# A change to a kernel

A Trainium2 kernel in raw Bass. Each change is traced through the code before it is run; then its result is given, and at the end why.

## The inputs

From the reference program:

~~~python
D_MODEL = 1024
BATCH = 1
SEQ = 256
DEPTH = 2
CHUNK = 64
Q_BLOCK = 128
N_A_LAYERS = DEPTH // 2
N_B_LAYERS = DEPTH - N_A_LAYERS
SSM_GROUP = 16
SSM_GROUPS = D_MODEL // SSM_GROUP
SSM_STATE = 64
DT_MIN = 0.001
DT_MAX = 0.1
N_HEADS = 16
QK_NOPE_DIM = 64
QK_ROPE_DIM = 32
V_HEAD_DIM = 64
Q_LORA_RANK = 256
KV_LORA_RANK = 256
ROPE_THETA = 10000.0
ATTN_SCALE = 1.0 / math.sqrt(QK_NOPE_DIM + QK_ROPE_DIM)
D_FF = ((8 * D_MODEL + 3 * 256 - 1) // (3 * 256)) * 256
EPS = 1e-6
DEPTH_2 = 1
N_META = 16
BLOCK_Q = 128
META_PAD = BLOCK_Q - N_META
ATTN_HEADS = 8
HEAD_DIM = 64
ATTN_WIDTH = ATTN_HEADS * HEAD_DIM
CONV_GROUPS = 8
CONV_WIDTH = 512
CONV_K = 3
D_FF_2 = 2816
NORM_EPS = 1e-6
IN_SPLITS = (ATTN_WIDTH, ATTN_WIDTH, ATTN_WIDTH, ATTN_HEADS,
             CONV_WIDTH, CONV_WIDTH, CONV_WIDTH, D_MODEL, D_MODEL)
IN_COLS = ATTN_WIDTH * 3 + ATTN_HEADS + CONV_WIDTH * 3 + D_MODEL * 2
_drawn_inputs = setup_inputs
def setup_inputs(seed=0):
    out = dict(first_inputs(seed))
    for name, value in second_inputs(seed + 1).items():
        if name != "x":
            out[name + "_2"] = value
    return out
def setup_inputs(seed=0):
    import zlib
    import numpy as np
    out = dict(_drawn_inputs(seed))
    spreads = {}
    factors = {'norm1_g': 8.0,
     'norm2_g': 4.294,
     's5_lam_re': 200.0,
     's5_log_dt': 2.708,
     's5_b_re': 3.537,
     's5_b_im': 3.44,
     's5_c_re': 3.438,
     's5_c_im': 3.49,
     's5_b_glu': 8.0,
     'kv_ada_b': 6.524,
     'kv_norm_g': 8.0,
     'kv_a_norm_g': 8.0,
     'k_nope_norm_g': 8.0,
     'k_rope_norm_g': 8.0,
     'mla_q_norm_g': 8.0,
     'mla_q_nope_norm_g': 8.0,
     'mla_q_rope_norm_g': 8.0,
     'b_forget_2': 95.088,
     'g_ffn2_post_2': 16.714,
     'meta_tokens_2': 6.545,
     'g_ffn1_pre_2': 8.0,
     'g_ffn1_post_2': 8.0,
     'g_mix_pre_2': 4.634,
     'g_mix_post_2': 7.512,
     'g_ffn2_pre_2': 3.071}
    for name, (base, spread) in spreads.items():
        noise = np.random.default_rng([zlib.crc32(name.encode()), seed]).standard_normal(out[name].shape)
        drawn = base * np.exp(spread * noise) if base else spread * noise
        out[name] = __import__('jax').numpy.asarray(drawn.astype(out[name].dtype))
    for name, factor in factors.items():
        out[name] = (out[name] * factor).astype(out[name].dtype)
    return out
~~~

## The kernel

This version passes the check below. Parts that the changes do not touch are left out, as marked.

~~~python
import math
import numpy as np
import concourse.bass as bass
from concourse import mybir
from contextlib import ExitStack
D = 1024
SEQ = 256
NMETA = 16
TALL = SEQ + NMETA
F = 2816
P = 128
KT = D // P
# ... lines 13 to 17 left out
GROUPS, GCH, NST = 64, 16, 64
# ... lines 19 to 91 left out
def build(nc, A, out):
    fp32, i32, f32r = mybir.dt.float32, mybir.dt.int32, mybir.dt.float32r
    ALU, ACT, AX = mybir.AluOpType, mybir.ActivationFunctionType, mybir.AxisListType
    MUL, ADD, SUB = ALU.mult, ALU.add, ALU.subtract
    ctx = ExitStack()
    with ctx:
# ... lines 98 to 106 left out
        MOD = sb("MOD", [P, 112])
        GS = sb("GS", [P, 5, KT])
# ... lines 109 to 119 left out
        HH = sb("HH", [P, KT, TALL], f32r)
# ... lines 121 to 125 left out
        PARTS = sb("PARTS", [P, ARENA_F], f32r)
        PS = ctx.enter_context(nc.psum_tensor("PS", [P, 8, 512], fp32))
# ... lines 128 to 143 left out
        HL, at = arena(at, KT, TALL, area=PARTS)
# ... lines 145 to 152 left out
        BDK = [None] + [arena(a, 2 * PAIRS * 32)[0] for a in (KW_AT, KW_AT + 2 * KT * P, LAYER_AT)]
# ... lines 154 to 162 left out
        BPOW, _ = arena(at - 4 * 512, 4, PAIRS, GCH)
# ... lines 164 to 175 left out
        BD = SQ[:, :, :].rearrange("p a b -> p (a b)")[:, 0:2 * PAIRS * 32].rearrange("p (i k c) -> p i k c", i=2, c=32)
# ... lines 177 to 196 left out
        WKN, _ = arena(at, 2, HEADS1 * NOPE)
# ... lines 198 to 262 left out
        AT = {}
# ... lines 264 to 267 left out
        def stream_ffn(label, gate, g0, up, u0, down):
# ... lines 269 to 271 left out
            FFN[label] = (gate, g0, up, u0, down)
# ... lines 273 to 278 left out
        stream("glu", w_view("s5_w_glu", 0), (0, KT), 0, D, 256)
# ... lines 280 to 302 left out
        for _label, _n in (("glu", 4), ("wo", 4), ("q2", 21), ("attn_br", 2), ("conv_br", 2), ("w_out", 4)):
# ... lines 304 to 319 left out
        names = """unit_done rope_used v_proj uq_packed kv_packed const_loaded x_loaded meta_loaded vrow_zero vrow_loaded c_loaded s5_loaded b_loaded cm_loaded pos_loaded bf_loaded
# ... lines 321 to 323 left out
            ada_used bu_ready prod_ready v_ready y_ready gelu_ready sig_ready
            silu_ready hid_ready kv_sq kv_stat kv_std kv_norm kr_rot kr_done hp_proj hp_sq hp_stat hp_ln hp_raw hp_std hp_scaled hp_rot hp_done
            v_copied hk_scaled hk_ready s_ready smax_ready exp_ready prob_ready pt_ready pt_copied o_ready o_copied
            rope_sin rope_ang meta_ready qk_copied v2_copied f_act meta_sum f_ready fb_ready fq_ready fb_copied fq_copied
            ada_acc ada_turn gelu_hi w_hi w_lo norm_hi hid_hi hid_lo o_hi post_scaled rope_cos mix_sum mix_hi conv_raw conv_hi o2_hi s2_ready s2_sb s2_max s2_exp s2_prob pt2_ready pt2_copied o2_ready o2_copied
            c_copied u_ready conv_ready gate_ready mix_ready mix_part out_copied stored
            gate_scaled up_read shift_hi rc_ready rc_copied f_scaled gat_scaled yg_ready xo_ready xo_copied yo_ready row_std
            dve_step act_step pool_step""".split()
        ada_loaded = [sem(f"ada_loaded{h}") for h in range(3)]
        S = {n: sem(n) for n in names}
        R_INIT, R_GLU, R_FFN0, R_WO, R_FFN1, R_Y2, R_X2, R_YM, R_XM, R_Y3, R_X3 = range(11)
        NORM_IN = [R_INIT, R_GLU, R_FFN0, R_WO, R_FFN1, R_Y2, R_X2, R_YM, R_XM, R_Y3]
        STAT_BANK = [5, 4, 0, 7, 7, 0, 7, 4, 7, 4]
        N_TOK = [SEQ] * 4 + [TALL] * 3 + [SEQ] * 3
        FFN_TOK = [SEQ, SEQ, TALL, SEQ]
        FFNS = ["ffn0", "ffn1", "ffn2", "ffn3"]
        FFN_H = [1, 3, 4, 6]
        FFN_OUT = [R_FFN0, R_FFN1, R_Y2, R_Y3]
        MT = FT // 2
        ADA_SHIFT1, ADA_SCALE1, ADA_GATE1, ADA_SHIFT2, ADA_SCALE2, ADA_GATE2 = range(0, 48, 8)
        KV_SHIFT, KV_SCALE = 96, 104
        SCALED = {0: 0, 2: 1}
        FFN_NORM = [1, 3, 4, 8]
        SUMMED = [1, 3, 4, 6, 8]
        IN_PARTS = {1: 0, 3: 1, 4: 2, 6: 3, 8: 4}
        PART_BANK = (4, 5)
        DOWN0_BANK = (2, 3, 6, 7)
        SIDE0_BANK = (0, 2, 6)
        S_BANK = (0, 1)
        OUT_BANK = (0, 1, 2, 3, 5, 6, 7, 0)
        ADA_LAST = ADA_FRONT + len(ADA_FFN0)
        ADA_LATE = len(ADA_MLA) - 2
        def sides(f, j, p):
            if f == 0:
                return [PS[:, SIDE0_BANK[(2 * j + side) % 3]:SIDE0_BANK[(2 * j + side) % 3] + 2, :] for side in range(2)]
            return [PS[:, 4 * p + 2 * side:4 * p + 2 * side + 2, :] for side in range(2)]
        def ada_unit(s):
            if s < ADA_FRONT:
                return 2 * s
            n = 2 * (s - ADA_LAST)
            return AT["ada_gap"] + n if n < 4 else AT["ada_late"] + n - 4
        KEYS = ((NMETA, P), (NMETA + P, P), (0, NMETA))
        def x_of(n):
            if n in (5, 7, 9):
                return YB[:, :, 0:N_TOK[n]]
            return X[:, :, TALL - N_TOK[n]:TALL]
        HP_LAST = {1: 1, 5: 2}
        HP_COUNT = {s: s + 1 - sum(t < s for t in HP_LAST) for s in range(10)}
        HP_GAIN = ["mla_q_rope_norm_g"] * 2 + ["mla_q_nope_norm_g"] * 4 + ["k_nope_norm_g"] * 4
        HP_ORDER = [0, 1, 2, 3, 4, 6, 5, 7, 8, 9]
        V_BANK = (6, 7, 4, 5)
        T_COARSE, T_FINE = (v.unsqueeze(1).broadcast_to([P, PAIRS, 8]) for v in
# ... lines 376 to 380 left out
        def _(sp):
            def take(u, dst, src, iteration=None, per=4):
# ... lines 383 to 385 left out
                sp.dma_start(dst, src).then_inc(w_loaded[u % SLOTS], 16)
# ... lines 387 to 422 left out
        def _(pool):
# ... lines 424 to 433 left out
            for name, rows in VROWS:
                src = A[name]
                flat = src.rearrange(" ".join("abc"[:len(src.shape)]) + " -> (" + " ".join("abc"[:len(src.shape)]) + ")") \
                    if len(src.shape) > 1 else src
# ... lines 438 to 440 left out
            for name, n in HEAD_GAINS:
                src = A[name] if len(A[name].shape) == 2 else A[name].unsqueeze(0)
                c = src.shape[1]
                at = VAT[name] % P
                pool.dma_start(VROW[at:at + 1, 1, 0:n * c].rearrange("p (n c) -> p n c", n=n),
                             src.unsqueeze(1).broadcast_to([1, n, c])).then_inc(S["vrow_loaded"], 16)
# ... lines 447 to 464 left out
        def _(act):
# ... lines 466 to 479 left out
            def std(n):
                T = N_TOK[n]
# ... lines 482 to 486 left out
            def gained(n, gains, m0, m1):
                x, T = x_of(n), N_TOK[n]
                for m in range(m0, m1):
                    act.wait_ge(S["res_ready"], KT * NORM_IN[n] + m + 1)
                    nc.scalar.activation(HH[:, m, 0:T], x[:, m, :], ACT.Copy, scale=gains[:, m:m + 1]).then_inc(S["norm_hi"], 1)
            def squared(n, m0, m1):
                x, T = x_of(n), N_TOK[n]
                for m in range(m0, m1):
                    act.wait_ge(S["res_ready"], KT * NORM_IN[n] + m + 1)
                    nc.scalar.activation(SQ[:, m, 0:T], x[:, m, :], ACT.Square).then_inc(S["norm_sq"], 1)
            def gains(name):
                return VEC[:, VAT[name]:VAT[name] + KT]
            def shift(n, col):
                for m in range(KT):
                    act.wait_ge(S["norm_scaled"], KT * SCALED[n] + m + 1)
                    nc.scalar.activation(H[:, m, 0:SEQ], H[:, m, 0:SEQ], ACT.Identity,
                                         bias=MOD[:, col + m:col + m + 1]).then_inc(S["h_ready"], 1)
            def high(n, col=None):
                T = N_TOK[n]
                for m in range(KT):
                    act.wait_ge(S["norm_scaled"], KT * SCALED[n] + m + 1)
                    if col is None:
                        ins = nc.scalar.copy(HH[:, m, 0:T], SQ[:, m, 0:T])
                    else:
                        ins = nc.scalar.activation(HH[:, m, 0:T], SQ[:, m, 0:T], ACT.Identity,
                                                   bias=MOD[:, col + m:col + m + 1])
                    ins.then_inc(S["norm_hi"], 1)
            def w_high(u, i=None, at=None):
# ... lines 515 to 517 left out
                nc.scalar.copy(WH[:, u % SLOTS, 0:w], RING[:, u % SLOTS, 0:w]).then_inc(S["w_hi"], 1)
# ... lines 519 to 521 left out
            def silu_ffn(f):
                T, u0, base = FFN_TOK[f], AT[FFNS[f]], MT * f
                def pair(j, p, q, i=None):
# ... lines 525 to 531 left out
                    w_high(u0 + 2 * q + 4, i)
                    act.wait_ge(S["hid_ready"], j + (base + 1))
                    nc.scalar.copy(HIDHP[:, j, :, 0:T], SG[:, p, :, 0:T]).then_inc(S["hid_hi"], 1)
                    w_high(u0 + 2 * q + 5, i)
                if f == 0:
                    for j in range(MT):
                        pair(j, j % 2, j)
                    for d in range(4, 16):
                        w_high(u0 + 2 * MT + d)
# ... lines 541 to 548 left out
                for d in range(4, 16):
                    w_high(u0 + 2 * MT + d)
                    if f == 1 and d in (6, 10, 14):
                        m = (d - 6) // 2
                        gained(4, gains("g_ffn1_pre_2"), m, m + 2)
                        squared(4, m, m + 2)
                    if f == 3 and d == 10:
                        for b in range(4):
                            act.wait_ge(S["xo_ready"], b + 1)
                            nc.scalar.copy(OUTT[:, b // 2, (b % 2) * 512:(b % 2) * 512 + 512], PS[:, b, :]).then_inc(S["xo_copied"], 1)
                    if f == 3 and d in (6, 10, 14):
                        m = (d - 6) // 2
                        squared(9, m, m + 2)
# ... lines 562 to 566 left out
            nc.scalar.activation(LROW[0:PAIRS, 2, :].rearrange("p (g n) -> p g n", g=2),
                                 LROW[0:PAIRS, 3, 0:2].unsqueeze(2).broadcast_to([PAIRS, 2, NST]), ACT.Exp).then_inc(S["lrow_act"], 1)
# ... lines 569 to 572 left out
            for b in range(2):
                act.wait_ge(S["xt_ready"], b + 1)
                nc.scalar.copy(X[:, 2 * b:2 * b + 2, NMETA:], PS[:, b, :].rearrange("p (m t) -> p m t", m=2)).then_inc(S["res_ready"], 2)
# ... lines 576 to 579 left out
            for b in range(2, 4):
                act.wait_ge(S["xt_ready"], b + 1)
                nc.scalar.copy(X[:, 2 * b:2 * b + 2, NMETA:], PS[:, b, :].rearrange("p (m t) -> p m t", m=2)).then_inc(S["res_ready"], 2)
# ... lines 583 to 588 left out
            def row_copy(s):
# ... lines 590 to 592 left out
                nc.scalar.copy(ROWS[:, s % 2, :], PS[:, 4 if s < ADA_FRONT else 7, :]).then_inc(S["row_copied"], 1)
            def rows_copy():
                act.wait_ge(S["unit_done"], ada_unit(ADA_FRONT - 1) + 2)
                nc.scalar.copy(ROWS[:, 0, :], PS[:, 4, :]).then_inc(S["row_copied"], ADA_FRONT - ADA_FIRST)
            def meta_copy():
                act.wait_ge(S["meta_ready"], 1)
                nc.scalar.copy(X[:, :, 0:NMETA], PS[:, 6, 0:KT * NMETA].rearrange("p (m t) -> p m t", m=KT)).then_inc(S["meta_used"], 1)
            def c_compact():
                act.wait_ge(S["ct_ready"], 1)
                for i, sign in enumerate((1.0, -1.0)):
                    for g in range(2):
                        rows = slice(64 * g, 64 * g + 64)
                        src = PS[rows, 2 * i:2 * i + 2, :].rearrange("p b (q g c) -> p (b q) g c", g=2, c=GCH)[:, :, g, :]
                        ins = nc.scalar.activation(CRE[rows, i, :, :], src, ACT.Copy, scale=sign)
                ins.then_inc(S["ct_used"], 1)
            def b_blocks(k):
# ... lines 609 to 611 left out
                for i in range(2):
                    if k == 0:
                        src, dst = BRAW[:, i, :, :], BD[:, i, :, :]
                    else:
                        act.wait_ge(S["b_pow"], 2 * k + i - 1)
                        src, dst = BPOW[:, 2 * (k % 2) + i, :, :], BDK[k].rearrange("p (i k c) -> p i k c", i=2, c=32)[:, i, :, :]
                    for g in range(2):
                        ins = nc.scalar.activation(dst[:, :, g * GCH:(g + 1) * GCH], src, ACT.Copy, scale=half[g])
# ... lines 620 to 627 left out
            def bt_out(k):
                for i in range(2):
                    act.wait_ge(S["bt_ready"], 2 * k + i + 1)
                    src = PS[:, 2 * i:2 * i + 2, :].rearrange("p b (k n) -> p (b k) n", n=P)
                    nc.scalar.copy(BT4[k][i], src).then_inc(S["bt_used"], 1)
            def k_out():
                act.wait_ge(S["kw_laid"], 2)
                for b in range(2):
                    act.wait_ge(S["k_ready"], b + 1)
                    for q in range(4):
                        rows = slice(32 * q, 32 * q + 32)
                        ins = nc.scalar.copy(KWD[rows, 4 * b:4 * b + 4, 1:, rows], KTAPS[rows, 4 * b:4 * b + 4, :, :])
                    ins.then_inc(S["k_used"], 1)
            def gelu(kt):
# ... lines 642 to 644 left out
                nc.scalar.copy(HH[:, kt, 0:SEQ], SQ[:, kt, 0:SEQ]).then_inc(S["gelu_hi"], 1)
# ... lines 646 to 661 left out
            act.wait_ge(S["ada_used"], 1)
            shift(0, ADA_SHIFT1)
            act.wait_ge(S["turn_cos"], 1)
            nc.scalar.activation(by_pair(SIN), by_pair(SIN), ACT.Sin, scale=2 * PI_IN)
            nc.scalar.activation(by_pair(COS), by_pair(COS), ACT.Sin, scale=-TWO_PI, bias=hpi).then_inc(S["turn_sin"], 1)
            c_blocks(0)
            c_blocks(1)
            act.wait_ge(S["ct_exp"], 2)
            nc.scalar.activation(RMUL[:, :, 1:], R4[:, 0, :].unsqueeze(2).broadcast_to([P, PAIRS, NCH - 1]), ACT.Copy)
            nc.scalar.activation(RMUL[:, :, 0:1], R4[:, 0, :].unsqueeze(2), ACT.Copy, scale=0.0).then_inc(S["r_ready"], 1)
            c_blocks(2)
            c_blocks(3)
            k_out()
            act.wait_ge(S["bu_ready"], KT)
            for kt in range(KT):
                gelu(kt)
                if kt in (1, 2):
                    w_highs("glu", kt - 1)
                if kt == 4:
                    rows_copy()
            w_highs("glu", 2, 3)
            for c in range(4):
# ... lines 684 to 701 stand in the diff
            squares(2)
            std(2)
            act.dma_start(POSI[:, :], A["positions"].broadcast_to([P, SEQ])).then_inc(S["pos_loaded"], 16)
            for m in range(KT):
                act.wait_ge(S["hk_scaled"], m + 1)
                nc.scalar.activation(HK[:, m, :], HK[:, m, :], ACT.Identity, bias=MOD[:, KV_SHIFT + m:KV_SHIFT + m + 1])\
                    .then_inc(S["hk_ready"], 1)
            shift(2, 48 + ADA_SHIFT1)
            act.wait_ge(S["rope_ang"], 1)
            nc.scalar.activation(SINQ[:, :], POSF[:, 0, :], ACT.Sin)
            nc.scalar.activation(COSQ[:, :], POSF[:, 1, :], ACT.Sin, scale=-1.0, bias=hpi)\
                .then_inc(S["rope_sin"], 1)
            act.wait_ge(S["unit_done"], AT["kva"] + 1)
            nc.scalar.preload_act_table_set("natural_log_exp_and_others")
            for b in range(3):
                rows = P if b < 2 else ROPE
                nc.scalar.activation(SQ[0:rows, b, 0:SEQ], PS[0:rows, b, 0:SEQ], ACT.Square).then_inc(S["kv_sq"], 1)
            act.wait_ge(S["unit_done"], AT["dq"] + 1)
            for b in range(3, 5):
                nc.scalar.activation(SQ[:, b, 0:SEQ], PS[:, b, 0:SEQ], ACT.Square).then_inc(S["kv_sq"], 1)
            act.wait_ge(S["kv_stat"], 1)
# ... lines 723 to 744 left out
            for n in range(4):
# ... lines 746 to 749 left out
                nc.scalar.copy(VT[:, n % 2, n // 2 * 512:(n // 2 + 1) * 512], PS[:, V_BANK[n], :]).then_inc(S["v_copied"], 1)
            for h in range(HEADS1 + 4):
# ... lines 752 to 760 left out
                if 2 <= h <= HEADS1 + 1:
# ... lines 762 to 765 left out
                    nc.scalar.copy(PT1[:, g % 4, :], PS[:, 2 + g % 2, 0:3 * P]).then_inc(S["pt_copied"], 1)
                if h == 11:
                    act.wait_ge(S["unit_done"], AT["ada_late"] + 2 * ADA_LATE)
                    act.wait_ge(S["ada_cols"], ADA_LAST + 2)
                    nc.scalar.copy(ROWS[:, 0, :], PS[:, 7, :]).then_inc(S["row_copied"], 1)
                if h >= 5 and h % 2 == 1:
                    k = (h - 5) // 2
                    act.wait_ge(S["o_ready"], k + 1)
                    nc.scalar.copy(OAH[:, k, :], PS[:, 4 + k % 2, 0:SEQ]).then_inc(S["o_hi"], 1)
                    if k >= 4:
                        w_highs("wo", k - 4)
            act.wait_ge(S["ada_used"], 3)
            nc.scalar.copy(HH[:, :, SEQ:SEQ + 2], MOD[:, 48 + ADA_SHIFT2:56 + ADA_SHIFT2].unsqueeze(2).broadcast_to([P, KT, 2]))\
                .then_inc(S["shift_hi"], 1)
            for c in range(4):
                gained(3, GS[:, 3, :], 2 * c, 2 * c + 2)
                if c != 2:
                    w_highs("ffn1", c - c // 3)
                squared(3, 2 * c, 2 * c + 2)
# ... lines 785 to 788 left out
            gained(4, gains("g_ffn1_pre_2"), 6, 8)
            w_highs("ffn2", 2)
            squared(4, 6, 8)
# ... lines 792 to 796 left out
            gained(6, gains("g_mix_pre_2"), 0, KT)
            w_highs("q2", 2)
            squared(6, 0, KT)
# ... lines 800 to 816 left out
            for i in range(11):
# ... lines 818 to 827 left out
                if 2 <= i <= HEADS2 + 1:
# ... lines 829 to 832 left out
                    nc.scalar.copy(PT2[:, g % 2, 0:384], PS[:, 2, 0:384])
                    nc.scalar.copy(PT2[0:NMETA, g % 2, 384:640], PS[0:NMETA, 3, 0:SEQ]).then_inc(S["pt2_copied"], 1)
                if i >= 4 and i % 2 == 0:
                    k = (i - 4) // 2
                    act.wait_ge(S["o2_ready"], 2 * k + 2)
                    nc.scalar.copy(O2H[:, k, :], PS[:, 4, 0:SEQ]).then_inc(S["o2_hi"], 1)
                if i == 4:
                    act.wait_ge(S["conv_raw"], 1)
                    nc.scalar.copy(CBH, SQ[:, 4:8, 0:SEQ]).then_inc(S["conv_hi"], 1)
# ... lines 842 to 846 left out
            for m in range(KT):
                act.wait_ge(S["mix_sum"], m + 1)
                nc.scalar.copy(HH[:, m, 0:SEQ], SQ[:, m, 0:SEQ]).then_inc(S["mix_hi"], 1)
# ... lines 850 to 852 left out
            gained(8, gains("g_ffn2_pre_2"), 0, KT)
            w_highs("ffn3", 2)
            squared(8, 0, KT)
# ... lines 856 to 859 left out
            squared(9, 6, 8)
# ... lines 861 to 864 left out
        def _(dve):
# ... lines 866 to 878 left out
            def low(n, gains, col=None):
                rstd(n)
                x, T = x_of(n), N_TOK[n]
                for m in range(KT + 2):
# ... lines 883 to 885 left out
                    if m >= 2:
                        k = m - 2
                        dve.wait_ge(S["norm_hi"], KT * IN_PARTS[n] + k + 1)
                        if col is None:
                            ins = V.tensor_tensor(HL[:, k, 0:T], SQ[:, k, 0:T], HH[:, k, 0:T].bitcast(fp32), SUB)
                        else:
                            ins = V.scalar_tensor_tensor(HL[:, k, 0:T], SQ[:, k, 0:T], MOD[:, col + k:col + k + 1],
                                                         HH[:, k, 0:T].bitcast(fp32), ADD, SUB)
                        ins.then_inc(S["h_ready"], 1)
            def rest(n, gains, m0, m1):
                x, T = x_of(n), N_TOK[n]
                for m in range(m0, m1):
                    dve.wait_ge(S["norm_hi"], KT * IN_PARTS[n] + m + 1)
                    V.scalar_tensor_tensor(HL[:, m, 0:T], x[:, m, :], gains[:, m:m + 1], HH[:, m, 0:T].bitcast(fp32), MUL, SUB)\
                        .then_inc(S["h_ready"], 1)
# ... lines 901 to 911 left out
            def w_low(u, i=None, at=None):
# ... lines 913 to 915 left out
                V.tensor_tensor(WL[:, u % SLOTS, 0:w], RING[:, u % SLOTS, 0:w], WH[:, u % SLOTS, 0:w].bitcast(fp32), SUB)\
# ... lines 917 to 938 left out
            def ffn(f):
                T, u0, base = FFN_TOK[f], AT[FFNS[f]], MT * f
                by_token = RSTD[:, 0:T].unsqueeze(1).broadcast_to([P, 2, T])
                def pair(j, p, q, i=None):
                    up = SQ[:, 2 * p:2 * p + 2, 0:T]
                    gate_side, up_side = sides(f, j, p)
# ... lines 945 to 947 left out
                    dve.wait_ge(S["unit_done"], j * 2 + (u0 + 1))
# ... lines 949 to 954 left out
                    dve.wait_ge(S["unit_done"], j * 2 + (u0 + 2))
# ... lines 956 to 968 left out
                    w_low(u0 + 2 * q + 4, i)
                    dve.wait_ge(S["hid_hi"], j + (base + 1))
                    V.tensor_tensor(HIDLP[:, j, :, 0:T], SG[:, p, :, 0:T], HIDHP[:, j, :, 0:T].bitcast(fp32), SUB)\
                        .then_inc(S["hid_lo"], 1)
                    w_low(u0 + 2 * q + 5, i)
# ... lines 974 to 985 left out
            def down_used(f, gate_col=None, following=None):
                u0 = AT[FFNS[f]] + 2 * MT
                for m in range(KT):
                    if m % 2 == 0:
                        c = m // 2
                        if c < 3:
                            for d in range(4 * c + 4, 4 * c + 7):
                                w_low(u0 + d)
# ... lines 994 to 999 left out
                        dve.wait_ge(S["unit_done"], u0 + 4 * c + 4)
                    T = FFN_TOK[f]
                    y = PS[:, DOWN0_BANK[m % 4] if f == 0 else 4 + m % 4, 0:T]
# ... lines 1003 to 1006 left out
                    else:
                        V.scalar_tensor_tensor(X[:, m, NMETA:], y, MOD[:, gate_col + m:gate_col + m + 1],
                                               X[:, m, NMETA:], MUL, ADD).then_inc(S["res_ready"], 1)
                    if f == 1 and m % 2:
                        rest(4, gains("g_ffn1_pre_2"), m - 1, m + 1)
                    if m % 2 and m < KT - 1:
                        w_low(u0 + 4 * (m // 2) + 7)
            posts = [0]
            def post(n, k, following, following_gains):
# ... lines 1016 to 1018 left out
                for m in range(KT + 2):
# ... lines 1020 to 1025 left out
                    if m >= 2:
                        rest(following, following_gains, m - 2, m - 1)
                posts[0] += 1
            def modulation(c0, c1, raw=None):
                link(V.tensor_tensor(MOD[:, c0:c1], PS[:, 7, c0:c1] if raw is None else raw, VEC[:, c0:c1], ADD))
# ... lines 1031 to 1033 left out
            def turned_modulation(n, c0, c1, j):
                raw = PS[:, PART_BANK[n], SEQ:SEQ + P].rearrange("p (g j) -> p j g", j=32)[:, j:j + (c1 - c0) // 4, :]
                dst, row = (v[:, c0:c1].rearrange("p (j g) -> p j g", g=4) for v in (MOD, VEC))
                link(V.tensor_tensor(dst, raw, row, ADD))
            def gain(k, col, g):
                return V.scalar_tensor_tensor(GS[:, k, :], MOD[:, col:col + KT], 1.0, VEC[:, g:g + KT], ADD, MUL)
# ... lines 1040 to 1052 left out
            link(V.tensor_scalar(L[5], L[5], MAGIC, None, SUB))
# ... lines 1054 to 1061 left out
            V.tensor_scalar(LAM[:, 2, :], LAM[:, 1, :], MAGIC14, MAGIC14, ADD, SUB)
            link(V.tensor_tensor(L[8], L[8], L[9], ADD))
            V.tensor_tensor(LAM[:, 3, :], LAM[:, 1, :], LAM[:, 2, :], SUB)
# ... lines 1065 to 1069 left out
            def by_channel(table, i, k):
                return table[:, i * CHUNK + k, :].unsqueeze(1).unsqueeze(3).broadcast_to([P, 2, PAIRS, GCH])
            def b_set(k):
# ... lines 1073 to 1079 left out
                V.tensor_tensor(dst[:, 0, :, :], dst[:, 0, :, :], BTMP[:, 1, :, :], SUB).then_inc(S["b_pow"], 1)
                V.tensor_tensor(dst[:, 1, :, :], dst[:, 1, :, :], BTMP[:, 0, :, :], ADD).then_inc(S["b_pow"], 1)
            T3 = CTMP[:, :, :, :].rearrange("p a b c -> p a (b c)")[:, :, 0:4 * PAIRS].rearrange("p a (n k) -> p a n k", k=PAIRS)
            def times(dst, at, n, a, b, dst_at=0):
                re, im = (a[:, i * CHUNK + at:i * CHUNK + at + n, :] for i in range(2))
                b_re, b_im = (v.unsqueeze(1).broadcast_to([P, n, PAIRS]) for v in b)
# ... lines 1086 to 1090 left out
                V.tensor_tensor(dst[:, dst_at:dst_at + n, :], t[0], t[1], SUB)
                return V.tensor_tensor(dst[:, CHUNK + dst_at:CHUNK + dst_at + n, :], t[2], t[3], ADD)
            V.tensor_scalar(L[15], power(0, 0), 1.0, None, SUB)
# ... lines 1094 to 1101 left out
            link(V.tensor_tensor(power(0, 1), PTMP[:, 0, 0:PAIRS], PTMP[:, 1, 0:PAIRS], SUB))
            V.tensor_tensor(L[16], L[16], L[17], ADD)
            V.tensor_tensor(L[18], L[18], L[19], SUB)
# ... lines 1105 to 1114 left out
            turn, high_part, low_part = (LAM[:, r, :].unsqueeze(2).broadcast_to([P, PAIRS, 8]) for r in (1, 2, 3))
# ... lines 1116 to 1120 left out
            link(V.tensor_scalar(TURNS[:, 0:4:3, :], TURNS[:, 0:4:3, :], MAGIC, MAGIC, ADD, SUB))
            link(V.tensor_tensor(TURNS[:, 2:6:3, :], TURNS[:, 2:6:3, :], TURNS[:, 0:4:3, :], SUB))
            link(V.tensor_tensor(TURNS[:, 2:6:3, :], TURNS[:, 2:6:3, :], TURNS[:, 1:5:3, :], ADD))
            by_step = f.rearrange("p k (a b) -> p k a b", b=8)
            link(V.tensor_tensor(by_step, part[2].unsqueeze(3).broadcast_to([P, PAIRS, 8, 8]),
                                 part[5].unsqueeze(2).broadcast_to([P, PAIRS, 8, 8]), ADD))
            link(V.tensor_scalar(m, f, MAGIC, MAGIC, ADD, SUB))
            link(V.tensor_tensor(f, f, m, SUB))
            V.tensor_scalar(m.bitcast(i32), f.bitcast(i32), 0x7FFFFFFF, None, ALU.bitwise_and).then_inc(S["turn_cos"], 1)
            def c_set(k):
# ... lines 1131 to 1137 left out
                V.tensor_tensor(a[:, 1, :, :], a[:, 1, :, :], t[:, 0, :, :], SUB).then_inc(S["c_pow"], 1)
# ... lines 1139 to 1145 left out
            scaled(0, GS[:, 0, :], H, "norm_scaled")
# ... lines 1147 to 1149 left out
            V.tensor_tensor(MOD[:, 0:8], PS[:, 7, 0:8], VEC[:, 0:8], ADD).then_inc(S["ada_used"], 1)
# ... lines 1151 to 1154 left out
            def turned_in(kt):
# ... lines 1156 to 1159 left out
                for tab, dst in ((COS, PC2), (SIN, PS2)):
                    t = tab[:, :, kt, :].unsqueeze(2).broadcast_to([P, 4, 2, NCH])
                    V.tensor_tensor(dst[kt], bu, t, MUL).then_inc(S["prod_ready"], 1)
            def turned(kt):
# ... lines 1164 to 1166 left out
                V.tensor_tensor(pc[:, :, 1, :], pc[:, :, 1, :], ps[:, :, 0, :], SUB).then_inc(S["v_ready"], 1)
            def states(kt):
                pc, ps = PC2[kt], PS2[kt]
                dve.wait_ge(S["z_ready"], kt + 1)
                V.tensor_tensor(pc[:, :, 0, :], pc[:, :, 0, :], ps[:, :, 1, :], SUB)
                V.tensor_tensor(pc[:, :, 1, :], pc[:, :, 1, :], ps[:, :, 0, :], ADD).then_inc(S["s_done"], 1)
            def scan(kt):
# ... lines 1174 to 1181 left out
                for tab, dst in ((SIN, PS2), (COS, PC2)):
                    t = tab[:, :, kt, :].unsqueeze(2).broadcast_to([P, 4, 2, NCH])
# ... lines 1184 to 1197 left out
                turned(kt)
                scan(kt)
                states(kt)
            dve.wait_ge(S["late_loaded"], 16)
            w_lows("glu", 0)
            for kt in range(KT):
                dve.wait_ge(S["gelu_hi"], kt + 1)
                V.tensor_tensor(HL[:, kt, 0:SEQ], SQ[:, kt, 0:SEQ], HH[:, kt, 0:SEQ].bitcast(fp32), SUB).then_inc(S["gelu_ready"], 1)
            w_lows("glu", 1, 2, 3)
            dve.wait_ge(S["ada_cols"], ADA_FRONT)
            modulation(16, 4 * ADA_FRONT)
            gain(1, ADA_SCALE2, VAT["norm2_g"])
            for k, (name, c) in enumerate((("g_ffn1_post_2", 0.5), ("g_mix_post_2", 1.0), ("g_ffn2_post_2", 0.5))):
                ins = V.tensor_scalar(GH[:, k, :], VEC[:, VAT[name]:VAT[name] + KT], c, None, MUL)
            ins.then_inc(S["ada_used"], 1)
            dve.wait_ge(S["ada_used"], 2)
            for m in range(KT):
                dve.wait_ge(S["sig_ready"], m + 1)
                v = SG[:, m // 2 % 2, m % 2, 0:SEQ]
                link(V.tensor_tensor(v, v, SQ[:, m, 0:SEQ], MUL))
                V.scalar_tensor_tensor(X[:, m, NMETA:], v, MOD[:, ADA_GATE1 + m:ADA_GATE1 + m + 1], X[:, m, NMETA:], MUL, ADD)\
# ... lines 1219 to 1228 stand in the diff
            ffn(0)
            ada_acc(0, 2)
            dve.wait_ge(S["ada_turn"], 1)
            turned_modulation(0, 40, 48, 0)
            down_used(0, ADA_GATE2)
            dve.wait_ge(S["ada_turn"], 2)
            for c0, c1, j in ((96, 112, 0), (48, 64, 4)):
                turned_modulation(1, c0, c1, j)
            gain(2, 48 + ADA_SCALE1, VAT["norm1_g"] + KT)
            link(gain(4, KV_SCALE, VAT["kv_norm_g"]))
            rstd(2)
            scaled(2, GS[:, 4, :], HK, "hk_scaled")
            scaled(2, GS[:, 2, :], H, "norm_scaled")
            R, K = slice(0, P), slice(0, ROPE)
            dve.wait_ge(S["pos_loaded"], 16)
            link(V.tensor_copy(POSF[R, 0, :], POSI[R, :]))
            link(V.tensor_scalar(POSF[R, 0, :], POSF[R, 0, :], CN[R, C_INV:C_INV + 1], None, MUL))
            link(V.tensor_scalar(POSF[R, 1, :], POSF[R, 0, :], 1.0 / TWO_PI, MAGIC, MUL, ADD))
            link(V.tensor_scalar(POSF[R, 1, :], POSF[R, 1, :], MAGIC, None, SUB))
            for c in (C1, C2, C3):
                link(V.scalar_tensor_tensor(POSF[R, 0, :], POSF[R, 1, :], -c, POSF[R, 0, :], MUL, ADD))
# ... lines 1250 to 1257 left out
            def packed(label, c, width, c0, n, dst, done):
                u = AT[label] + c
                dve.wait_ge(w_loaded[u % SLOTS], 16 * (u // SLOTS + 1))
                src = slot(u, 2, 8 * width).rearrange("p k (h c) -> p k h c", c=width)[:, :, :, c0:c0 + n]
                V.tensor_copy(dst[:, :, c * 8 * n:(c + 1) * 8 * n].rearrange("p k (h c) -> p k h c", c=n), src).then_inc(S[done], 1)
# ... lines 1263 to 1296 left out
            def turned_q(s):
                dve.wait_ge(S["hp_rot"], s + 1)
                sin, cos = (t[:, :].unsqueeze(1).broadcast_to([P, 2, SEQ]) for t in (SINQ, COSQ))
# ... lines 1300 to 1308 left out
            for s in range(10):
# ... lines 1310 to 1313 left out
                if s == 3:
                    dve.wait_ge(S["dve_step"], steps[0])
                    V.tensor_copy(KH[NOPE:QK1, :, :], KR[K, 1, :].unsqueeze(1).broadcast_to([ROPE, HEADS1, SEQ])).then_inc(S["kr_done"], 1)
# ... lines 1317 to 1331 left out
            def heads_low(k):
                dve.wait_ge(S["o_hi"], k + 1)
                V.tensor_tensor(OAL[:, k, :], PS[:, 4 + k % 2, 0:SEQ], OAH[:, k, :].bitcast(fp32), SUB).then_inc(S["o_copied"], 1)
# ... lines 1335 to 1359 left out
            gain(3, 48 + ADA_SCALE2, VAT["norm2_g"] + KT).then_inc(S["ada_used"], 1)
            w_lows("wo", 1, 2, 3)
            dve.wait_ge(S["shift_hi"], 2)
            V.tensor_tensor(HL[:, :, SEQ:SEQ + 2], MOD[:, 48 + ADA_SHIFT2:56 + ADA_SHIFT2].unsqueeze(2).broadcast_to([P, KT, 2]),
                            HH[:, :, SEQ:SEQ + 2].bitcast(fp32), SUB)
            for m in range(KT):
                if m % 2 == 0:
                    dve.wait_ge(S["unit_done"], AT["wo"] + m // 2 + 1)
                V.scalar_tensor_tensor(X[:, m, NMETA:], PS[:, (6 + m) % 8, 0:SEQ], MOD[:, 48 + ADA_GATE1 + m:49 + ADA_GATE1 + m],
                                       X[:, m, NMETA:], MUL, ADD).then_inc(S["res_ready"], 1)
                if m % 2:
                    rest(3, GS[:, 3, :], m - 1, m + 1)
# ... lines 1372 to 1389 left out
            V.tensor_tensor(XMETA, HH[:, :, 0:32].bitcast(fp32), HL[:, :, 0:32].bitcast(fp32), ADD).then_inc(S["meta_sum"], 1)
            rstd(6)
            r_own = RSTD[:, NMETA:].unsqueeze(1).broadcast_to([P, 2, SEQ])
            r_all = RSTD[:, :].unsqueeze(1).broadcast_to([P, 2, TALL])
            r_conv = STD[:, CONV_FROM:TALL].unsqueeze(1).broadcast_to([P, 2, TCONV])
# ... lines 1395 to 1411 left out
            for g in range(4):
                src = PS[32 * g:32 * g + NMETA, 2, :]
                dve.wait_ge(S["meta_sum"], g + 1)
                if g == 0:
                    V.tensor_copy(VMETA, src).then_inc(S["meta_sum"], 1)
                else:
                    V.tensor_tensor(VMETA, src, VMETA, ADD).then_inc(S["meta_sum"], 1)
# ... lines 1419 to 1430 left out
            for i in range(4):
# ... lines 1432 to 1436 left out
                if i == 1:
                    dve.wait_ge(S["f_act"], 1)
                    link(V.scalar_tensor_tensor(FROW[0:HEADS2, 4, :], FROW[0:HEADS2, 0, :], 0.0, FROW[0:HEADS2, 3, :], ALU.min, SUB))
                    V.tensor_tensor_scan(FROW[0:HEADS2, 5, :], one[0:HEADS2].broadcast_to([HEADS2, TALL]), FROW[0:HEADS2, 4, :],
# ... lines 1441 to 1451 left out
            def heads2_low(k):
                dve.wait_ge(S["o2_hi"], k + 1)
                V.tensor_tensor(O2L[:, k, :], PS[:, 4, 0:SEQ], O2H[:, k, :].bitcast(fp32), SUB).then_inc(S["o2_copied"], 1)
# ... lines 1455 to 1460 left out
            for i in range(11):
# ... lines 1462 to 1504 left out
                if i == 5:
                    dve.wait_ge(S["conv_hi"], 1)
                    V.tensor_tensor(CBL, SQ[:, 4:8, 0:SEQ], CBH.bitcast(fp32), SUB).then_inc(S["conv_ready"], 1)
            for c in range(2):
                dve.wait_ge(S["unit_done"], AT["attn_br"] + c + 1)
                dve.wait_ge(S["gate_ready"], 2)
                for m in range(4 * c, 4 * c + 7):
# ... lines 1512 to 1518 left out
                    if m >= 4 * c + 3:
                        k = m - 3
                        dve.wait_ge(S["mix_hi"], k + 1)
                        V.tensor_tensor(HL[:, k, 0:SEQ], SQ[:, k, 0:SEQ], HH[:, k, 0:SEQ].bitcast(fp32), SUB)\
# ... lines 1523 to 1546 left out
        def _(pe):
# ... lines 1548 to 1552 left out
            def stat(n):
                T = N_TOK[n]
# ... lines 1555 to 1564 left out
            def linear(u, banks, src, T, first=None, k0=0):
# ... lines 1566 to 1568 left out
                for t, b in enumerate(banks):
                    for k in range(kts):
                        if first is not None and t == 0:
                            pe.wait_ge(S[first[0]], first[1] + k + 1)
                        ins = mm(PS[:, b, 0:T], w[:, k, t * P:(t + 1) * P], src[:, k, 0:T], k == 0, k == kts - 1)
                ins.then_inc(S["unit_done"], 1)
            def keep_busy(n, src, bank=7):
                for k in range(n):
                    mm(PS[:, bank, 0:SEQ], src[:, k % 4, 0:P], src[:, k % 4, 0:SEQ], True, True)
# ... lines 1578 to 1583 left out
            def mm3(o, w, x, start, stop):
                (wh, wl), (xh, xl) = w, x
                mm(o, wl, xh, start, False)
                mm(o, wh, xh, False, False)
                return mm(o, wh, xl, False, stop)
            def linear3(u, banks, src, T, first=None):
# ... lines 1590 to 1592 left out
                for t, b in enumerate(banks):
                    for k in range(kts):
                        if first is not None and t == 0:
                            pe.wait_ge(S[first[0]], first[1] + k + 1)
                        ins = mm3(PS[:, b, 0:T] if isinstance(b, int) else b, [v[:, k, t * P:(t + 1) * P] for v in w],
                                  [v[:, k, 0:T] for v in src], k == 0, k == kts - 1)
                ins.then_inc(S["unit_done"], 1)
            def ada_rows(s):
# ... lines 1601 to 1612 left out
                for h in range(2):
# ... lines 1614 to 1617 left out
                    for k in range(KT):
                        g = slice(32 * (k % 4), 32 * (k % 4) + 32)
                        ins = mm(PS[g, b, c0:c0 + 256], CACT[:, k:k + 1].broadcast_to([P, 32]), w[:, k, :], k < 4, k >= 4)
                    ins.then_inc(S["unit_done"], 1)
            def ada_cols(s):
# ... lines 1623 to 1627 left out
                if s >= 4:
                    pe.wait_ge(S["ada_used"], 1)
# ... lines 1630 to 1648 left out
                ins.then_inc(S["ada_cols"], ADA_LATE)
            def ada_ffn1(i):
                pe.wait_ge(S["ada_sum"], 2 * (len(ADA_FFN0) + i) + 2)
                for m in range(4):
                    ins = mm(PS[:, 3, 384 + 4 * i + m:385 + 4 * i + m], SUM_ROWS[i][:, m * P:(m + 1) * P], one, True, True)
                ins.then_inc(S["ada_cols"], 1)
            def ada_part(s):
                n, j = (0, s) if s < 2 else (1, s - 2)
                pe.wait_ge(S["ada_sum"], 2 * s + 2)
                for g in range(4):
                    ins = mm(PS[32 * g:32 * g + 32, PART_BANK[n], 0:P], CN[:, C_PICK + 31 - j:C_PICK + 63 - j],
                             SUM_ROWS[s % 3][:, g * P:(g + 1) * P], j == 0, s in (1, len(ADA_FFN0) - 1))
                ins.then_inc(S["ada_cols"], 1)
            def ada_turn(n):
                pe.wait_ge(S["ada_acc"], n + 1)
                nc.tensor.transpose(PS[:, PART_BANK[n], SEQ:SEQ + P], ACC[:, :], ident).then_inc(S["ada_turn"], 1)
            def ada_cols_front():
                pe.wait_ge(S["row_copied"], ADA_FRONT)
                pe.wait_ge(S["ada_used"], 1)
                n = ADA_FRONT - ADA_FIRST
                for m in range(4):
                    cols = PS[:, 7, 4 * ADA_FIRST:4 * ADA_FRONT].rearrange("p (s m) -> p s m", m=4)[:, :, m]
                    ins = mm(cols, ROWS[:, 0, m * P:(m + 1) * P], CN[:, C_SELS:C_SELS + n], True, True)
                ins.then_inc(S["ada_cols"], n)
            def outer(u, src, T, first, sides):
                split(u + sides[-1])
                w = [parts(v, KT, 256) for v in (u, u + 1)]
                for k in range(KT):
                    pe.wait_ge(S["h_ready"], first + k + 1)
                    for side in sides:
                        for t in range(2):
                            ins = mm3(PS[:, 2 * side + t, 0:T], [v[:, k, t * P:(t + 1) * P] for v in w[side]],
                                      [v[:, k, 0:T] for v in src], k == 0, k == KT - 1)
                        if k == KT - 1:
                            ins.then_inc(S["unit_done"], 1)
            def ffn(f):
                T, u0, hb = FFN_TOK[f], AT[FFNS[f]], MT * f
                TM = T + 2 if f < 2 else T
                def gate_up(j, q, p, i=None, first=None):
                    if not (isinstance(j, int) and j < 2):
                        pe.wait_ge(S["up_read"], j + (hb - 1))
                    for side in range(2):
                        u = u0 + 2 * q + side
                        split(u, i)
                        if f == 0 and side == 1 and q >= 2 and q % 2 == 0:
                            for s in range(SUMS_BY_PAIR[q - 2] // 2, SUMS_BY_PAIR[q] // 2):
                                ada_part(s)
                        if f == 1 and side == 1 and isinstance(j, int) and j == MT - 1:
                            ada_ffn1(0)
                            ada_ffn1(1)
                        if isinstance(j, int) and j == 1 and side == 1:
                            pe.wait_ge(S["norm_std"], FFN_NORM[f] + 1)
                        if f == 0 and side == 1:
                            pe.wait_ge(S["gate_scaled"], j)
                        w = parts(u, KT, 256)
                        for t in range(2):
                            for k in range(KT):
                                if first is not None and side == 0 and t == 0:
                                    pe.wait_ge(S["h_ready"], first + k + 1)
                                o = sides(f, j, p)[side][:, t, 0:TM]
                                ins = mm3(o, [v[:, k, t * P:(t + 1) * P] for v in w],
                                          [v[:, k, 0:TM] for v in (HH, HL)], k == 0, k == KT - 1)
                        ins.then_inc(S["unit_done"], 1)
                if f == 1:
                    pe.wait_ge(S["res_ready"], KT * R_WO + 6)
                if f in (0, 3):
                    outer(u0, (HH, HL), TM, KT * FFN_H[f], (0, 1))
                else:
                    outer(u0, (HH, HL), TM, KT * FFN_H[f], (0,))
                    outer(u0, (HH, HL), TM, KT * FFN_H[f], (1,))
                stat(FFN_NORM[f])
                gate_up(1, 1, 1)
                if f == 0:
                    for j in range(2, MT):
                        gate_up(j, j, j % 2)
                else:
                    with pe.Fori(1, MT // 2) as i:
                        gate_up(i * 2, 0, 0, i)
                        gate_up(i * 2 + 1, 1, 1, i)
                    gate_up(MT - 1, MT - 1, 0)
                u0 += 2 * MT
                pe.wait_ge(S["hid_ready"], hb + MT - 1)
                pe.wait_ge(S["hid_lo"], hb + MT - 1)
                def down(c, i, h):
                    u, k0, k1 = u0 + 4 * c + h, DOWN_K[h], DOWN_K[h + 1]
                    split(u, i, 8)
                    w = parts(u, k1 - k0, 256)
                    for t in range(2):
                        for k in range(k0, k1):
                            b = DOWN0_BANK[2 * (c % 2) + t] if f == 0 else 4 + 2 * (c % 2) + t
                            ins = mm3(PS[:, b, 0:T], [v[:, k - k0, t * P:(t + 1) * P] for v in w],
# ... lines 1740 to 1827 left out
            def bt_of(k):
                for i in range(2):
# ... lines 1830 to 1834 left out
                    for kt in range(KT):
                        blocks = BD.rearrange("p i k c -> p (i k c)") if k == 0 else BDK[k]
                        src = blocks[:, (i * KT + kt) * P:(i * KT + kt + 1) * P]
                        ins = nc.tensor.transpose(PS[:, 2 * i + kt // 4, (kt % 4) * P:(kt % 4 + 1) * P], src, ident)
# ... lines 1839 to 1909 left out
            pe.wait_ge(S["ada_used"], 1)
# ... lines 1911 to 1925 left out
            for c in range(4):
                if c >= 2:
                    pe.wait_ge(S["sig_ready"], 2 * (c - 1))
                linear3(AT["glu"] + c, [2 * (c % 2), 2 * (c % 2) + 1], (HH, HL), SEQ, first=("gelu_ready", 0) if c == 0 else None)
# ... lines 1930 to 1943 left out
            linear(AT["dq"], [3, 4], H, SEQ, first=("h_ready", KT * 2))
# ... lines 1945 to 1956 left out
            def project(s):
                w, i, src = (WQR, s, QA) if s < 2 else (WQN, s - 2, QA) if s < 6 else (WKN, s - 6, CKV)
# ... lines 1959 to 1964 left out
                for j in range(2):
                    c0 = (2 * i + j) * P
                    for k in range(2):
                        ins = mm(PS[:, s % 2, j * SEQ:(j + 1) * SEQ], w[:, k, c0:c0 + P], src[:, k, :], k == 0, k == 1)
# ... lines 1969 to 2036 left out
            for c in range(4):
                linear3(AT["wo"] + c, [(6 + 2 * c) % 8, (7 + 2 * c) % 8], (OAH, OAL), SEQ, first=("o_copied", 0) if c == 0 else None)
# ... lines 2039 to 2042 left out
            own = tuple(h[:, :, NMETA:] for h in (HH, HL))
            conv = tuple(h[:, :, CONV_FROM:] for h in (HH, HL))
            outer(AT["q2"], own, SEQ, KT * 5, (0, 1))
            stat(6)
            linear3(AT["k2"], [4, 5], (HH, HL), TALL)
            pe.wait_ge(S["norm_std"], 7)
            linear3(AT["k2"] + 1, [6, 7], (HH, HL), TALL)
# ... lines 2050 to 2053 left out
            for c in range(2):
# ... lines 2055 to 2058 left out
                for tt, (t0, n) in enumerate(KEYS):
                    for k in range(KT):
# ... lines 2061 to 2066 left out
                        ins = mm3(PS[0:n, tt, c * 256:(c + 1) * 256], [v[:, k, t0:t0 + n] for v in (HH, HL)],
# ... lines 2068 to 2073 left out
            for k in range(KT):
                ins = mm3(PS[0:HEADS2, 3, 0:TALL], [v[:, k, :] for v in w], [v[:, k, :] for v in (HH, HL)], k == 0, k == KT - 1)
            ins.then_inc(S["unit_done"], 1)
            pe.wait_ge(S["qk_copied"], 4)
            def forget_sums(h0):
                for h in (h0, h0 + 1):
                    if h >= 2:
                        pe.wait_ge(S["fb_copied"], h - 1)
                    mm(PS[:, 2 + h % 2, 0:TALL], ident[0:HEADS2, h:h + 1].broadcast_to([HEADS2, P]), FROW[0:HEADS2, 5, :], True, True)\
# ... lines 2083 to 2157 left out
            for k in range(4):
                pe.wait_ge(S["o2_copied"], k + 1)
                for t in range(4):
                    ins = mm3(PS[:, t, 0:SEQ], [v[:, k, t * P:(t + 1) * P] for v in w], [v[:, k, :] for v in (O2H, O2L)], k == 0, k == 3)
# ... lines 2162 to 2168 left out
            for k in range(KT):
                pe.wait_ge(S["mix_ready"], k + 1)
                for c in range(2):
                    for t in range(2):
                        ins = mm3(PS[:, 2 * c + t, 0:SEQ], [v[:, k, t * P:(t + 1) * P] for v in w[c]],
                                  [v[:, k, 0:SEQ] for v in (HH, HL)], k == 0, k == KT - 1)
                    if k == KT - 1:
                        ins.then_inc(S["unit_done"], 1)
            for c in range(2, 4):
                if c == 3:
                    pe.wait_ge(S["res_ready"], KT * R_YM + 1)
                linear3(u + c, OUT_BANK[2 * c:2 * c + 2], (HH, HL), SEQ)
# ... lines 2181 to 2206 left out
~~~

## The check

Each version is built for the chip and then run in the instruction-level simulator with its race detector on. The run must end, and the outputs must be finite and agree with the reference within bounds. A version can fail by a data race, a semaphore race, a deadlock, NaN or inf, wrong values, a read of memory that it has not written, or a refusal by the build. The simulator fills memory that was never written with NaN and refuses most reads of bytes that still belong to an earlier tile. The race detector takes semaphore waits and drains, with what follows from them, as order. Queue order serves between TensorE's matmuls and transposes, except in the row-tile case below; on another engine it does not order a compute instruction's write after an earlier compute instruction's read, whatever the distance. It also counts as data races, when nothing orders them, two engines on one PSUM bank and 32-partition quadrant, reads included; two matmuls from different row tiles of one tiling mode into one bank and quadrant; and two Pool instructions in which different Q7 cores both read or both write the same 16 partitions, the cores being counted from each operand's start partition. A wait on an engine's compute instruction covers its earlier compute instructions. Most reads of SBUF or PSUM bytes last written under another tensor's name are refused, padding included.

## Change 1, to the kernel above

~~~diff
--- before.py
+++ after.py
@@ -684,18 +684,19 @@
                 act.wait_ge(S["unit_done"], AT["glu"] + c + 1)
                 if c >= 2:
                     act.wait_ge(S["res_ready"], KT * R_GLU + 2 * (c - 1))
+                if c == 3:
+                    act.wait_ge(S["ada_used"], 2)
+                    nc.scalar.copy(HH[:, :, SEQ:SEQ + 2], MOD[:, ADA_SHIFT2:ADA_SHIFT2 + KT].unsqueeze(2).broadcast_to([P, KT, 2]))\
+                        .then_inc(S["shift_hi"], 1)
+                    gained(1, GS[:, 1, :], 0, 2)
                 for half in range(2):
                     nc.scalar.activation(SG[:, c % 2, half, 0:SEQ], PS[:, 2 * (c % 2) + half, 0:SEQ], ACT.Sigmoid,
                                          bias=vec("s5_b_glu", 2 * c + half)).then_inc(S["sig_ready"], 1)
                 if 1 <= c < 3:
                     w_highs("ffn0", c - 1)
-            act.wait_ge(S["ada_used"], 2)
-            nc.scalar.copy(HH[:, :, SEQ:SEQ + 2], MOD[:, ADA_SHIFT2:ADA_SHIFT2 + KT].unsqueeze(2).broadcast_to([P, KT, 2]))\
-                .then_inc(S["shift_hi"], 1)
-            act.wait_ge(S["unit_done"], AT["glu"] + 4)
-            for c in range(4):
+            for c in range(1, 4):
                 gained(1, GS[:, 1, :], 2 * c, 2 * c + 2)
-                squared(1, 2 * c, 2 * c + 2)
+            squared(1, 0, KT)
             w_highs("ffn0", 2, 3)
             std(1)
             silu_ffn(0)
@@ -1219,10 +1220,12 @@
                     .then_inc(S["res_ready"], 1)
                 if m in (3, 5):
                     w_lows("ffn0", m // 2 - 1)
-            dve.wait_ge(S["shift_hi"], 1)
-            V.tensor_tensor(HL[:, :, SEQ:SEQ + 2], MOD[:, ADA_SHIFT2:ADA_SHIFT2 + KT].unsqueeze(2).broadcast_to([P, KT, 2]),
-                            HH[:, :, SEQ:SEQ + 2].bitcast(fp32), SUB)
-            rest(1, GS[:, 1, :], 0, KT)
+                if m == 5:
+                    dve.wait_ge(S["shift_hi"], 1)
+                    V.tensor_tensor(HL[:, :, SEQ:SEQ + 2], MOD[:, ADA_SHIFT2:ADA_SHIFT2 + KT].unsqueeze(2).broadcast_to([P, KT, 2]),
+                                    HH[:, :, SEQ:SEQ + 2].bitcast(fp32), SUB)
+                    rest(1, GS[:, 1, :], 0, 2)
+            rest(1, GS[:, 1, :], 2, KT)
             w_lows("ffn0", 2)
             tile_sums(1)
             w_lows("ffn0", 3)
~~~

### Trace

1. The diff, hunk by hunk.
 - ACT, GLU loop: a `c == 3` block now holds the wait on `ada_used` >= 2, the copy of shift columns into `HH[:, :, 256:258]` with its `shift_hi` increment, and `gained(1, GS[:, 1, :], 0, 2)`. These stand before the two sigmoids of c = 3, which read PSUM banks 2 and 3.
 - ACT, after the loop: the old copy and its waits on `ada_used` and on `unit_done` at `AT["glu"] + 4` go. `gained` runs for m = 2..7, and `squared(1, 0, KT)` runs once afterwards instead of in pairs.
 - DVE: at m == 5 come the wait on `shift_hi`, the write of `HL[:, :, 256:258]` and `rest(1, ..., 0, 2)`, which increments `h_ready` twice. `rest(1, ..., 2, KT)` follows the loop.
 - PE: nothing changes.

2. Does the early `gained` overwrite HH while the GLU matmuls still read it? `linear3(AT["glu"] + c, ..., (HH, HL), SEQ)` reads `HH[:, k, 0:256]` for all four c. At c = 3 the ACT queue first waits `act.wait_ge(S["unit_done"], AT["glu"] + c + 1)`, which is glu + 4 and is incremented by the last GLU matmul. The removed wait is therefore still present in the loop. The HH writes are ordered, and so are the HL writes, since DVE waits on `shift_hi` and `norm_hi`, both raised after that point.

3. Are the operands of `gained(1, ..., 0, 2)` ready? It waits for `res_ready` >= 8 * 1 + 1 = 9 and then 10. At c = 3 ACT has already waited for 8 + 2 * 2 = 12, so X blocks 0 to 3 are written. `GS[:, 1, :]` comes from `gain(1, ADA_SCALE2, ...)`, issued on DVE before the `ada_used` increment to 2. `MOD[:, ADA_SHIFT2:...]` is columns 24 to 31, inside `modulation(16, 4 * ADA_FRONT)`, and the old copy read the same columns behind the same wait. The value of ADA_FRONT is left out, but the move does not alter the producer or its wait.

4. Can ACT and DVE now wait on each other?
 - DVE m = 0, 1 need `sig_ready` 1, 2 from c = 0. m = 2, 3 need 3, 4 from c = 1. ACT c = 2 needs `res_ready` 10, which is m = 1.
 - ACT c = 3 needs `res_ready` 12, which is m = 3. DVE m = 4, 5 need `sig_ready` 5, 6 from ACT c = 2.
 - After m = 5, DVE runs `w_lows("ffn0", 1)`. Its partner is `w_highs("ffn0", c - 1)` at c = 2, which stands before the c = 3 block in ACT order. DVE then waits for `shift_hi` >= 1.
 - ACT c = 3 depends on no DVE step later than m = 3, and on PE glu + 3, which waits `sig_ready` >= 4. `shift_hi` rises, `norm_hi` reaches 1 and 2, and DVE passes `rest`.
 - DVE m = 6, 7 need `sig_ready` 7, 8, which ACT issues after its `gained`. No cycle closes.

5. Same-engine hazards on DVE. `rest` reads X blocks 0 and 1, which DVE itself wrote. The Trainium skill's VectorE page says that the DRAIN does not make a same-engine read-after-write safe. Here the path is DVE `res_ready` 10, ACT `gained`, `norm_hi`, DVE wait, so semaphores order it. The HL tail reads HH columns 256:258 behind `shift_hi`. Both hold.

6. Counts. `norm_hi`: IN_PARTS[1] = 0, `gained` gives 1, 2 and then 3..8, and `rest` waits m + 1. `h_ready`: `shift(0)` gives 8, then `rest` gives 9, 10 and 11..16, and `outer` in ffn0 waits 8 * FFN_H[0] + k + 1 = 9 + k. The totals agree with the old ones.

7. `squared(1, 0, KT)` writes `SQ[:, m, 0:256]`. DVE reads `SQ[:, m, 0:SEQ]` in the gating product before `res_ready` 8 + m + 1, and `squared` waits on exactly that. `stat(1)` stands after `outer` on PE, and `outer` needs only `h_ready`, so the late squares block nothing that they depend on.

8. What does the early `h_ready` release? Formerly every increment 9..16 came after DVE m = 7, hence after `sig_ready` = 8, that is, after every sigmoid had read its bank. Now 9 and 10 come after m = 5, which has waited only for `sig_ready` 6. In `ffn(0)` PE runs `outer(u0, (HH, HL), TM, KT * FFN_H[f], (0, 1))`. For k = 0 it waits `pe.wait_ge(S["h_ready"], first + k + 1)` = 9 and then writes `PS[:, 2 * side + t, 0:258]`: banks 0 and 1 for side 0, banks 2 and 3 for side 1.

9. Who still reads banks 2 and 3? GLU c = 3 was written to banks `[2 * (c % 2), 2 * (c % 2) + 1]` = 2, 3. The readers are `nc.scalar.activation(SG[:, 1, half, 0:SEQ], PS[:, 2 + half, 0:SEQ], ACT.Sigmoid, ...)` at c = 3, issued on ACT after `gained(1, ..., 0, 2)`. The chain to PE is: ACT `gained` m = 0 raises `norm_hi` to 1, DVE `rest` raises `h_ready` to 9, PE `mm3` writes bank 2 with start True. The chain leaves ACT at `gained`, which precedes the sigmoids in ACT order, so none of its links covers the reads.

10. Does another PE wait cover the reads?
 - `split(u + sides[-1])` concerns ffn0 units 0 and 1. Their high parts come at ACT c = 1 and 2, and their low parts at DVE m = 3 and 5, all before the c = 3 sigmoids.
 - The GLU loop on PE waits at most `sig_ready` 2 * (3 - 1) = 4.
 - Inside `ffn`, `pe.wait_ge(S["res_ready"], KT * R_WO + 6)` runs only `if f == 1`. It protects the same banks where `rest(3)` is interleaved, and f = 0 has no counterpart.
 - For k = 1, `h_ready` 10 gives no more. Only k = 2 (`h_ready` 11) comes after m = 7 and `sig_ready` 8, and by then k = 0 and 1 have been written.
 - Lines 1930 to 1943 on PE, around the call of `ffn(0)`, are left out. A wait there on `sig_ready` 8 would close this; nothing printed shows one.

11. Banks 0 and 1 for comparison: their last readers are the c = 2 sigmoids, `sig_ready` 5 and 6, which DVE has waited for by m = 5. Side 0 is ordered, and the conflict is confined to side 1 in banks 2 and 3. The PSUM page of the Trainium skill makes a TensorE write with a ScalarE read on one bank and quadrant a collision, and asks for a guard by bank. The start True matmul could also replace GLU results before the sigmoid reads them.

12. Weighing. Hazards on HH, HL, X and SQ close, the counts agree, and no deadlock forms. The one open fault is the ffn0 `outer` write of banks 2 and 3 at k = 0, unordered against the c = 3 sigmoid reads. An order-based detector reports it on any schedule unless an unprinted PE wait stands between. The forecast is a data race on PSUM banks 2 and 3.

Verdict before the run: it fails with a data race (chance of passing: 23 in 100).

### Result

The version failed with a data race.

~~~text
PsumBankConflict: PSUM bank conflict (core 0): PE WRITE(PS) and the earlier Activation READ(PS) both use PSUM bank 2, partitions 0-31, and nothing orders them: the earlier instruction is Activation instruction #128 and engine PE is only synchronized with Activation instructions through #126.
Prior Instruction I-1034 : ACT Activation out=[dt.float32@SG_set+544:[[1088, 128], [1, 256]]] in=[dt.float32@PS_set+1024:[[4096, 128], [1, 256]], dt.float32@VEC_set+158:[[256, 128], [1, 1]], 1, 0] func=ActivationFunctionType.Sigmoid  update:S[sig_ready]++1
Current Instruction I-5717 :  PE Matmult out=[dt.float32@PS_set+1024:[[4096, 128], [1, 258]]] in=[dt.float32r@HH_set:[[2176, 128], [1, 258]], dt.float32r@WL_set+2304:[[9216, 128], [1, 128]]] start_tensor_calc=True stop_tensor_calc=False tile_size=(128, 128) tile_position=(0, 0) 
~~~

## Trying a fix

Steps 8 to 10 found this: PE matmult I-5717 writes bank 2 while sigmoid I-1034, Activation #128, reads it; PE knows Activation only through #126. PE must wait for all eight sig_ready increments before ffn0's outer, keeping the early HH and HL work where it is.

~~~diff
--- before.py
+++ after.py
@@ -1715,4 +1715,6 @@
                 if f == 1:
                     pe.wait_ge(S["res_ready"], KT * R_WO + 6)
+                if f == 0:
+                    pe.wait_ge(S["sig_ready"], KT)
                 if f in (0, 3):
                     outer(u0, (HH, HL), TM, KT * FFN_H[f], (0, 1))
~~~

The eighth sig_ready increment follows both c = 3 sigmoids, so banks 2 and 3 are free before outer starts. Those sigmoids need GLU matmuls, res_ready 12 and ada_used 2, none of which depends on ffn0's outer, so no cycle arises. No count changes. The remaining risk is a second race behind this one, though the HH, HL and SQ orders close in the printed code. Chance of passing: 91 in 100.

The patched version passed the check.

The run confirms that PE's wait for `sig_ready` 8 orders the c = 3 sigmoids before `outer`; the patched version was not run on a chip. It cures the fault but adds more order than needed. "PE must wait for all eight" before `outer` is false: side 0 writes banks 0 and 1, which need 6. Its overlap with those sigmoids is given up; a wait before side 1's first matmul at k = 0 suffices.

## Why change 1 failed

The check's bank rule and the Trainium skill's PSUM page decide the case: engines sharing a bank and quadrant need order. Before the change, `rest(1, GS[:, 1, :], 0, KT)` followed DVE m = 7, so the first ffn0 `h_ready` wait also covered every sigmoid. On a chip, overlap raises `PSUM_COLLISION`, and a start matmul could replace the GLU result before it is read (not run).

The trace in hindsight. The forecast before the first run was right, and steps 8 and 9 decided it. One clause of step 10 claims too much: the DVE low parts of ffn0 units 0 and 1, at m = 3 and 5, are not ordered before the c = 3 sigmoids, because of this DVE loop ACT at c = 3 waits only for `res_ready` 12, which m = 3 raises before its low part. They do not wait for those sigmoids either, so the step's conclusion stands. In step 7, "`outer` needs only `h_ready`" leaves out its call of `split`, which step 10 names; the parts of units 0 and 1 come before the squares in the ACT order or wait for none of them, so that step's conclusion stands too. Step 10 depended on left-out PE lines for the absence of a `sig_ready` 8 wait; the failing run settles that nothing there ordered the reads. The patched version supplies that wait.

To carry over. When a producer's first increments are moved ahead of the last reads of a PSUM bank, check whether the consumer's first wait was also what protected that bank, and which banks its first matmuls write.
